# A change to a kernel

A Trainium2 kernel in raw Bass. Each change is traced through the code before it is run; then its result is given, and at the end why.

## The inputs

From the reference program:

~~~python
D_MODEL = 1024
BATCH = 1
SEQ = 128
DEPTH = 2
DEC_BATCH = 1
DEC_SEQ = 512
PAST_LEN = 128
GRID_W = 64
N_MIXERS = 4
DEEPNORM_ALPHA = (2.0 * DEPTH) ** 0.25
DEEPNORM_BETA = (8.0 * DEPTH) ** -0.25
ADA_CHUNKS = 6
NORM_EPS = 1e-5
M_HEADS = 4
M_DK = 128
M_DV = 256
M_CHUNK = 64
M_FGATE_BIAS = 3.0
G_HEADS = 4
G_DK = 128
G_DV = 256
G_GATE_RANK = 16
G_GATE_NORM = 16.0
G_CHUNK = 32
NA_HEADS = 16
NA_HD = 64
NA_ROWS = 8
NA_COLS = 16
NA_BAND = 2 * NA_COLS
NA_NCB = GRID_W // NA_COLS
MLA_HEADS = 16
MLA_Q_LORA = 512
MLA_KV_LORA = 256
MLA_NOPE = 64
MLA_ROPE = 32
MLA_VD = 64
ROPE_BASE = 10000.0
Q_BLOCK = 128
PEER_HEADS = 8
PEER_NKEYS = 128
PEER_EXPERTS = PEER_NKEYS * PEER_NKEYS
PEER_KDIM = 256
PEER_HALF = PEER_KDIM // 2
PEER_TOPK = 16
PEER_TBLOCK = 128
kernel_name = 'hybrid_diffusion_trunk_step'
~~~

The reference program's inputs, by name, type and shape:

~~~text
x_prompt: float32 [1, 128, 1024]
x_sample: float32 [1, 512, 1024]
c: float32 [1, 1024]
c_ctx: float32 [1024]
state_mlstm_C: float32 [1, 2, 4, 128, 256]
state_mlstm_n: float32 [1, 2, 4, 128]
state_mlstm_m: float32 [1, 2, 4]
state_gla_S: float32 [1, 2, 4, 128, 256]
cache_na_k: float32 [1, 128, 16, 64]
cache_na_v: float32 [1, 128, 16, 64]
cache_mla_ckv: float32 [1, 128, 256]
cache_mla_kpe: float32 [1, 128, 32]
ada_w: float32 [2, 1024, 6144]
ada_b: float32 [2, 6144]
ln_mix_g: float32 [2, 1024]
ln_mix_b: float32 [2, 1024]
ln_ffn_g: float32 [2, 1024]
ln_ffn_b: float32 [2, 1024]
mlstm_w_in: float32 [1024, 3088]
mlstm_b_gate: float32 [16]
mlstm_norm_w: float32 [1024]
mlstm_w_out: float32 [1024, 1024]
gla_w_in: float32 [1024, 3104]
gla_w_gate2: float32 [2, 16, 512]
gla_b_gate2: float32 [2, 512]
gla_norm_w: float32 [256]
gla_w_out: float32 [1024, 1024]
na_w_in: float32 [1024, 3072]
na_rpb: float32 [16, 15, 31]
na_w_out: float32 [1024, 1024]
mla_w_in: float32 [1024, 800]
mla_q_norm: float32 [512]
mla_w_qup: float32 [512, 1536]
mla_kv_norm: float32 [256]
mla_w_kvup: float32 [256, 2048]
mla_w_out: float32 [1024, 1024]
peer_w_q: float32 [2, 1024, 2048]
peer_subkeys: float32 [2, 8, 2, 128, 128]
peer_u: float32 [2, 16384, 1024]
peer_v: float32 [2, 16384, 1024]
~~~

## The kernel

This version passes the check below. Parts that the changes do not touch are left out, as marked.

~~~python
from contextlib import ExitStack
import numpy as np
import concourse.bass as bass
from concourse import mybir
F32 = mybir.dt.float32
U32 = mybir.dt.uint32
ALU = mybir.AluOpType
ACT = mybir.ActivationFunctionType
AX = mybir.AxisListType
P = 128
D = 1024
KD = D // P
HALF = 512
SEQ, DEC_SEQ = 128, 512
NT = (SEQ + DEC_SEQ) // P
# ... lines 16 to 19 left out
NH, DK, DV = 4, 128, 256
# ... lines 21 to 24 left out
EH, TOPK, NKEYS = 8, 16, 128
# ... lines 26 to 43 left out
    at, where = 0, {}
# ... lines 45 to 50 left out
def allocate(nc, ctx, const_cols):
    m = Mem()
    def sb(name, shape, dt=F32):
        return ctx.enter_context(nc.sbuf_tensor(name, shape, dt))
    m.X = sb("X", [P, NT, D])
    m.mod = sb("mod", [P, 3, 2, D])
    m.lnw = sb("lnw", [P, 2, D])
    m.cst = sb("cst", [P, const_cols])
    m.big = sb("big", [P, 2 * RING * D])
    m.wrk = sb("wrk", [P, 14336])
    m.W = m.wrk[:, 0:8192].rearrange("p (s k n) -> p s k n", s=2, k=KD)
    m.hT = m.wrk[:, 8192:13312].rearrange("p (t k n) -> p t k n", t=NT, k=KD)
    m.H = m.wrk[:, 8192:13312].rearrange("p (t n) -> p t n", t=NT)
    m.y = sb("y", [P, D])
    m.yT = sb("yT", [P, KD, P])
# ... lines 66 to 73 left out
    m.ps = ctx.enter_context(nc.psum_tensor("ps", [P, 8, HALF], F32))
# ... lines 75 to 77 left out
class Stage:
    def __init__(self, nc, name):
        self.nc, self.name, self.sems, self.ctx = nc, name, [], ExitStack()
    def sem(self, name):
        self.sems.append(self.nc.alloc_semaphore(f"{self.name}_{name}"))
        return self.sems[-1]
# ... lines 84 to 92 left out
FIRST = 2 * D // HALF
# ... lines 94 to 102 left out
        w_full = [st.sem(f"w_full{g}") for g in range(FIRST)]
        ps_full, row_done, c_loaded, c_step, stored, stream_in, cleared, bias_in, next_in = (
            st.sem(n) for n in ("ps_full", "row_done", "c_loaded", "c_step", "stored", "stream_in", "cleared",
                                "bias_in", "next_in"))
        slot = [m.big[:, g * KD * HALF:(g + 1) * KD * HALF].rearrange("p (k n) -> p k n", k=KD) for g in range(FIRST)]
        rows = m.scr[:, 0:FIRST * P]
# ... lines 109 to 163 left out
def project_and_rows(nc, m, a):
# ... lines 165 to 167 left out
    flat = lambda x: x.rearrange("p a n -> p (a n)")
# ... lines 169 to 171 left out
    KV, KH, SLOTS = 6, 3, 3
# ... lines 173 to 182 left out
    def at(parts, j):
        for x, first, n in parts:
            if first <= j < first + n:
                return x[:, (j - first) * P:(j - first + 1) * P]
    def spans(parts):
        for x, first, n in parts:
            layer, g = tasks[first]
            yield x, layer, slice(g * HALF, (g + n) * HALF)
    after_unit = lambda j: -(-(320 + 87 * j) // 69)
    with Stage(nc, "proj0") as st:
        w_full = [st.sem("w_full0"), st.sem("w_full1")]
        rows_in = [st.sem("rows_in_prompt"), st.sem("rows_in_latents")]
# ... lines 195 to 203 left out
        def _(sp):
            for c in range(2):
                for n in (1, 0):
                    row = a["rows"][0, c, n * D:(n + 1) * D]
                    sp.dma_start(m.mod[:, n, c, :], row.partition_broadcast(P)).then_inc(rows_in[c], 16)
            sp.dma_start(wg, w[:, :, NP_:NP_ + G]).then_inc(wg_full, 16)
            def load_rows_of(j):
                layer, g = tasks[j]
# ... lines 212 to 240 left out
        def _(dve):
# ... lines 242 to 255 left out
            def accumulate(j):
                if j >= 2:
                    dve.wait_ge(row_full, j - 1)
                for k in range(KV):
# ... lines 260 to 262 left out
                    for c in range(2):
                        part, weight = slot[i % SLOTS][:, k % KH, :], m.silu_c[:, k, c:c + 1]
                        if k == 0:
                            ins = dve.tensor_scalar(acc[j % 2][c], part, weight, None, ALU.mult)
                        else:
                            dve.wait_ge(acc_done, (j * KV + k - 1) * 2 + c + 1)
                            ins = dve.scalar_tensor_tensor(out=acc[j % 2][c], in0=part, scalar=weight, in1=acc[j % 2][c],
# ... lines 270 to 286 left out
        def _(pe):
            def transpose(t):
                pe.wait_ge(modulated, t * 2 + 2)
                if t > 0:
                    pe.wait_ge(copied, t)
                for k in range(KD):
                    tr = pe.transpose(m.ps[:, 5 + k // 4, (k % 4) * P:(k % 4 + 1) * P], m.y[:, k * P:(k + 1) * P],
                                      m.ident)
                tr.then_inc(transposed, 1)
# ... lines 296 to 329 left out
            done = 0
# ... lines 331 to 345 left out
        def _(act):
            def copy(t):
                act.wait_ge(transposed, t + 1)
                act.copy(flat(m.hT[:, t]), flat(m.ps[:, 5:7, :])).then_inc(copied, 1)
# ... lines 350 to 363 left out
    m.ident = view("ident")
# ... lines 365 to 379 left out
        self.sem, self.steps = sem, steps.split()
    def at(self, i, step):
        return i * len(self.steps) + self.steps.index(step) + 1
# ... lines 383 to 388 left out
def mlstm_scan(nc, m, a):
    FW, BW = 0, 1
    base = [m.wrk[:, 0:8192], m.mod[:].rearrange("p a c n -> p (a c n)")]
    at = [0]
# ... lines 393 to 415 left out
    with Stage(nc, "mlstm") as st:
# ... lines 417 to 478 left out
                    act.wait_ge(dve_[d].sem, dve_[d].at(i, "shifted"))
# ... lines 480 to 493 left out
        def _(pe):
# ... lines 495 to 498 left out
            def rows(i):
# ... lines 500 to 502 left out
            def round_(i, at_end=False):
                first = is_first(i)
                tiles = tiles_of(pe, i)
                for d in range(2):
# ... lines 507 to 511 left out
                    for n in range(2):
                        for h in range(NH):
                            tr = pe.transpose(bank(d, n)[:, h * P:(h + 1) * P],
# ... lines 515 to 526 left out
                for d in range(2):
                    pe.wait_ge(dve_[d].sem, dve_[d].at(i, "S"))
                    for h in range(NH):
                        tr = pe.transpose(bank(d, 0)[:, h * P:(h + 1) * P], E[d][:, h * P:(h + 1) * P], m.ident)
                    tr.then_inc(pe_[d].sem, 1)
                    for h in range(NH):
                        tr = pe.transpose(bank(d, 1)[:, h * P:(h + 1) * P], qs[d][:, h * P:(h + 1) * P], m.ident)
# ... lines 534 to 569 left out
        def _(dve):
# ... lines 571 to 590 left out
            def round_(i, at_end=False):
                first = is_first(i)
                tiles = tiles_of(dve, i)
# ... lines 594 to 596 left out
                    dve.wait_ge(ahead_pe[d].sem, ahead_pe[d].at(i, "rows"))
# ... lines 598 to 687 left out
NORM = "st0 st1 mv eps rstd centred gained"
def layer_norm(nc, dve, m, order, act_order, i, y, out, ready, passed, rows=None):
    stats, mv, rs = m.stat[:, 0:12], m.stat[:, 12:14], m.stat[:, 14:15]
    own = lambda step: dve.wait_ge(order.sem, order.at(i, step))
    rows = m.lnw if rows is None else rows
# ... lines 693 to 709 left out
def layer_norm_sqrt(act, m, order, act_order, i):
    act.wait_ge(order.sem, order.at(i, "eps"))
    act.activation(m.stat[:, 14:15], m.stat[:, 14:15], ACT.Sqrt).then_inc(act_order.sem, 1)
def mixer_output(nc, m, a, layer):
    w = a[("mlstm_w_out", "gla_w_out")[layer]].rearrange("(k p) n -> p k n", p=P)
    norm_w = a[("mlstm_norm_w", "gla_norm_w")[layer]]
    W = m.wrk[:, 0:KD * D].rearrange("p (k n) -> p k n", k=KD)
# ... lines 717 to 721 left out
    with Stage(nc, f"out{layer}") as st:
# ... lines 723 to 726 left out
        passed, norm_loaded, next_in = (st.sem(n) for n in ("passed", "norm_loaded", "next_in"))
# ... lines 728 to 730 left out
        def _(sp):
# ... lines 732 to 737 left out
            for n in (1, 0):
                for c in range(2):
                    row = a["rows"][layer, c, (3 + n) * D:(4 + n) * D]
# ... lines 741 to 748 left out
        def _(pe):
            def tile(t):
                first = is_first(t)
                pe.wait_ge(head.sem, head.at(t, "gated"))
                if not first:
                    pe.wait_ge(copied, t)
                for k in range(KD):
                    tr = pe.transpose(m.ps[:, k // 4, (k % 4) * P:(k % 4 + 1) * P], m.y[:, k * P:(k + 1) * P], m.ident)
                tr.then_inc(transposed, 1)
                if not first:
                    pe.wait_ge(rest.sem, rest.at(t - 1, "scaled"))
# ... lines 760 to 790 left out
        def _(dve):
            def head_norm(t):
# ... lines 793 to 803 left out
                dve.scalar_tensor_tensor(out=var, in0=var, scalar=float(layer == 1), in1=mv[:, :, 1], op0=ALU.mult,
                                         op1=ALU.add).then_inc(head.sem, 1)
                own("ms")
                dve.tensor_scalar(var, var, EPS, None, ALU.add).then_inc(head.sem, 1)
# ... lines 808 to 812 left out
                for h in range(NH):
                    y = m.y[:, h * DV:(h + 1) * DV]
                    if layer == 0:
                        ins = dve.tensor_scalar(y, hh(h), mv[:, h, 0:1], var[:, h:h + 1], ALU.subtract, ALU.mult)
                    else:
                        ins = dve.tensor_scalar(y, hh(h), var[:, h:h + 1], None, ALU.mult)
                    ins.then_inc(head.sem, 1)
# ... lines 820 to 825 left out
            def residual(t, c):
                dve.wait_ge(product, t + 1)
                if not is_first(t):
                    dve.wait_ge(rest.sem, rest.at(t - 1, "done"))
                dve.tensor_tensor(z, m.ps[:, 2:4, :].rearrange("p b n -> p (b n)"), m.mod[:, 2, c, :],
                                  ALU.mult).then_inc(rest.sem, 1)
                dve.wait_ge(rest.sem, rest.at(t, "scaled"))
                dve.scalar_tensor_tensor(out=z, in0=m.X[:, t, :], scalar=ALPHA, in1=z, op0=ALU.mult,
                                         op1=ALU.add).then_inc(rest.sem, 1)
# ... lines 835 to 843 left out
def load_rows(sp, m, a, layer, first, which, ln, sem, rows=None):
    for n in which:
        for c in range(2):
            row = a["rows"][layer, c, (first + n) * D:(first + n + 1) * D]
            sp.dma_start(m.mod[:, n, c, :], row.partition_broadcast(P)).then_inc(sem, 16)
    for n, name in enumerate(("g", "b")):
        sp.dma_start((m.lnw if rows is None else rows)[:, n, :], a[f"ln_{ln}_{name}"][layer].partition_broadcast(P)).then_inc(sem, 16)
ROUTE = ("mx0 mx1 ix0 ix1 cut0 cut1 mxb0 mxb1 ixb0 ixb1 idxf0 idxf cand mxc ixc cutc mxd neg ixd "
         "row col rc hot picked pair expert rsum gate")
# ... lines 853 to 865 stand in the diff
    return m.route_gate[:, (ROUTED + j) * TOPK:(ROUTED + j + 1) * TOPK]
def deferred_tile(m):
    return row_of(m.big, 2)
# ... lines 869 to 891 stand in the diff
    u, v = (a[name].rearrange("l e n -> (l e) n") for name in ("peer_u", "peer_v"))
    flat = lambda x: x.rearrange("p a n -> p (a n)")
    wq, sk = query_weights(m), sub_keys(m)
    ring_u = [row_of(m.wrk, r) for r in range(RU)]
    ring_v = [m.lnw[:, 0], m.lnw[:, 1], row_of(m.big, 14), row_of(m.big, 5)] + \
# ... lines 897 to 905 stand in the diff
        at[0] += n
        return m.qk[:, at[0] - n:at[0]]
    qh = [m.qhT[:, 0], m.qhT[:, 1]]
# ... lines 909 to 919 left out
    xm_ps = flat(m.ps[:, 4:6, :])
    three = lambda ap: ap.rearrange("p (a b) -> p a b", b=TOPK)
    four = lambda ap: ap.rearrange("p (c a b) -> p c a b", c=2, b=TOPK)
    sum_bank = lambda i: 6 * (i // 2 % 2)
# ... lines 924 to 930 stand in the diff
        route_pe = Order(st.sem("route_pe"), "qh scores")
        prep = Order(st.sem("prep"), "scaled shifted")
        gelu = Order(st.sem("gelu"), "sq cubic arg half weight")
        gelu_act = Order(st.sem("gelu_act"), "tanh")
        fin = Order(st.sem("fin"), NORM + " done")
# ... lines 936 to 941 stand in the diff
        rows_in, used_u, used_v, diagonals, summed, xT_done, xT_copied, passed, gather_passed, shown = (
            st.sem(n) for n in ("rows_in", "used_u", "used_v", "diagonals", "summed", "xT_done",
                                "xT_copied", "passed", "gather_passed", "shown"))
        block = st.block()
        @block.sync
        def _(sp):
            load_rows(sp, m, a, layer, 3, (2,), "ffn", rows_in, ln_rows)
            for n in range(1, EH // 2):
                for e in range(2):
# ... lines 951 to 956 stand in the diff
                    sp.wait_ge(fin.sem, fin.at(k, "done"))
                    sp.dma_start(y, m.X[:, t, :]).then_inc(stored, 16)
# ... lines 959 to 979 stand in the diff
                    for k in range(KD):
                        mm = pe.matmul(m.ps[:, 2, p * P:(p + 1) * P], wq[e][:, k, p * P:(p + 1) * P], xT[t][:, k, :],
                                       start=k == 0, stop=k == KD - 1)
                mm.then_inc(route_pe.sem, 1)
            def scores(R):
                pe.wait_ge(act_qh.sem, act_qh.at(R, "qh"))
                if R >= 1:
                    pe.wait_ge(act_scores.sem, act_scores.at(R - 1, "scores"))
                for p in range(2):
                    mm = pe.matmul(m.ps[:, 3, p * P:(p + 1) * P], qh[R % 2][:, p * P:(p + 1) * P],
                                   sk[:, routes[R][0], p * NKEYS:(p + 1) * NKEYS], start=True, stop=True)
                mm.then_inc(route_pe.sem, 1)
            def sum_v(i, r):
# ... lines 993 to 997 left out
                for h in range(2):
                    mm = pe.matmul(m.ps[:, b + h, :], diag[r], ring_v[r % RV][:, h * HALF:(h + 1) * HALF],
                                   start=r == 0 and i % 2 == 0, stop=r == on_pe(i) - 1 and i % 2 == 1)
                mm.then_inc(used_v, 1)
            def group(i):
# ... lines 1003 to 1008 stand in the diff
                        scores(coming[0])
                    if r == 10 and len(coming) == 2:
                        queries(coming[1])
                    if r == 14 and len(coming) == 2:
                        scores(coming[1])
            transpose(0)
            for R in range(2):
                queries(R)
                scores(R)
# ... lines 1018 to 1020 left out
            scores(2)
            pe.wait_ge(xT_copied, NT)
            for i in range(N):
# ... lines 1024 to 1033 stand in the diff
            def copy_scores(R):
                act.wait_ge(route_pe.sem, route_pe.at(R, "scores"))
                if R >= 1:
                    act.wait_ge(route.sem, route.at(R - 1, "cut1"))
                act.copy(s, m.ps[:, 3, 0:2 * NKEYS]).then_inc(act_scores.sem, 1)
# ... lines 1039 to 1041 left out
            def show_tile(p):
                if p >= 1:
                    act.wait_ge(used_u, p * 2 * TOPK)
                act.copy(xm_ps, xm[tile(2 * p)]).then_inc(shown, 1)
            def diagonal(i):
                act.wait_ge(gelu.sem, gelu.at(i, "weight"))
                for r in range(on_pe(i)):
                    if i >= 1:
                        act.wait_ge(used_v, (i - 1) * TOPK + r + 1)
                    act.activation(diag[r], m.ident, ACT.Copy, scale=wv[i % 2][:, r:r + 1]).then_inc(diagonals, 1)
            def group(i):
# ... lines 1053 to 1055 left out
                now = period_routes[i]
                coming = period_routes[i + 1] if i + 1 < N else []
                if i % 2 == 0 and i >= 2 and last_pair[tile(i - 2)] == i // 2 - 1 and tile(i - 2) in finished:
                    layer_norm_sqrt(act, m, fin, fin_act, finished.index(tile(i - 2)))
                if len(now) == 2:
                    copy_scores(now[1])
                if coming:
                    copy_queries(coming[0])
                if now:
                    exp(now[0])
                if coming:
                    copy_scores(coming[0])
                if len(now) == 2:
                    exp(now[1])
                if len(coming) == 2:
# ... lines 1071 to 1076 stand in the diff
            act.wait_ge(prep.sem, prep.at(0, "shifted"))
            show_tile(0)
            copy_queries(1)
            copy_xT(1)
            copy_xT(2)
            exp(0)
            copy_scores(1)
            copy_xT(3)
            copy_xT(4)
            copy_queries(2)
            exp(1)
# ... lines 1088 to 1094 stand in the diff
                if i >= 1 or r >= RU:
                    pool.wait_ge(used_u, i * TOPK + r + 1 - RU)
                pool.sem_inc(gather_passed, 1)
                pool.indirect_dma_start(ring_u[r % RU], None, u, bass.IndirectOffsetOnAxis(
                    ap=expert_slot(m, slot_at[work[i]])[:, r:r + 1], axis=0)).then_inc(landed_u[r % RU], 16)
            def row_v(i, r):
                if i >= 1 or r >= RV:
                    pool.wait_ge(used_v, i * TOPK + r + 1 - RV)
                elif r == 4:
                    pool.wait_ge(prep.sem, prep.at(NT - 1, "shifted"))
                pool.sem_inc(gather_passed, 1)
                pool.indirect_dma_start(ring_v[r % RV], None, v, bass.IndirectOffsetOnAxis(
                    ap=expert_slot(m, slot_at[work[i]])[:, r:r + 1], axis=0)).then_inc(landed_v[r % RV], 16)
# ... lines 1108 to 1118 left out
            for r in range(HALF_ROWS, TOPK):
                row_v(0, r)
                row_u(1, r)
            for i in range(1, N - 1):
                routed(i + 1)
                for r in range(TOPK):
                    row_v(i, r)
# ... lines 1126 to 1145 stand in the diff
                def own(step):
                    dve.wait_ge(route.sem, route.at(R, step))
                if k == 0:
                    dve.wait_ge(act_scores.sem, act_scores.at(R, "scores"))
# ... lines 1150 to 1152 left out
                elif k == 1:
# ... lines 1154 to 1210 left out
                elif k == 12:
                    own("picked")
                    dve.tensor_reduce(three(pair), four(hot), AX.X, ALU.add).then_inc(route.sem, 1)
                    own("pair")
                    dve.scalar_tensor_tensor(out=expert_slot(m, slot), in0=half(pair, 0), scalar=float(NKEYS),
                                             in1=half(pair, 1), op0=ALU.mult, op1=ALU.add).then_inc(route.sem, 1)
# ... lines 1217 to 1221 left out
            def dot(i, r):
# ... lines 1223 to 1225 left out
                dve.wait_ge(landed_u[r % RU], (i * 2 + r // RU + 1) * 16)
                dve.scalar_tensor_tensor(out=ring_u[r % RU], in0=ring_u[r % RU], scalar=1.0, in1=xm_ps, op0=ALU.mult,
                                         op1=ALU.mult, accum_out=act_u[i % 2][:, r:r + 1]).then_inc(used_u, 1)
            def gelu_argument(i):
                own, b = lambda step: dve.wait_ge(gelu.sem, gelu.at(i, step)), i % 2
                dve.wait_ge(used_u, (i + 1) * TOPK)
                dve.tensor_tensor(t1[b], act_u[b], act_u[b], ALU.mult).then_inc(gelu.sem, 1)
                own("sq")
                dve.tensor_scalar(t1[b], t1[b], 0.044715, 1.0, ALU.mult, ALU.add).then_inc(gelu.sem, 1)
                own("cubic")
                dve.tensor_tensor(t1[b], t1[b], act_u[b], ALU.mult).then_inc(gelu.sem, 1)
            def gelu_weight(i):
                b = i % 2
                dve.wait_ge(gelu_act.sem, gelu_act.at(i, "tanh"))
                dve.scalar_tensor_tensor(out=wv[b], in0=tanh[b], scalar=1.0, in1=act_u[b], op0=ALU.add, op1=ALU.mult)\
                    .then_inc(gelu.sem, 1)
                dve.wait_ge(gelu.sem, gelu.at(i, "half"))
                dve.tensor_tensor(wv[b], wv[b], gate_slot(m, slot_at[work[i]]), ALU.mult).then_inc(gelu.sem, 1)
            def tail_sum():
                for k in range(HALF_ROWS):
                    weight = wv[(N - 1) % 2][:, HALF_ROWS + k:HALF_ROWS + k + 1]
# ... lines 1247 to 1256 stand in the diff
                t, b = tile(2 * p), sum_bank(2 * p)
                last = p == N // 2 - 1
                dve.wait_ge(used_v, (p + 1) * 2 * TOPK - (HALF_ROWS if last else 0))
                dve.wait_ge(summed, p + NT)
                sums = flat(m.ps[:, b:b + 2, :])
                if last:
                    dve.wait_ge(tail_done, HALF_ROWS)
                    dve.tensor_tensor(tail_acc, sums, tail_acc, ALU.add).then_inc(tail_done, 1)
                    dve.wait_ge(tail_done, HALF_ROWS + 1)
                    sums = tail_acc
                dve.tensor_tensor(gated, sums, m.mod[:, 2, min(t, 1), :], ALU.mult).then_inc(gate_sums.sem, 1)
                dve.wait_ge(gate_sums.sem, gate_sums.at(p, "gated"))
                dve.tensor_tensor(m.X[:, t, :], m.X[:, t, :], gated, ALU.add).then_inc(summed, 1)
                if last_pair[t] == p and t in finished:
                    k = finished.index(t)
                    dve.wait_ge(summed, NT + p + 1)
# ... lines 1273 to 1278 stand in the diff
                if now:
                    route_piece(now[0], 0)
                gelu_weight(i)
                done = 1
                for r in range(TOPK):
                    if i + 1 < N:
# ... lines 1285 to 1296 stand in the diff
                dot(0, r)
                if r < 14:
                    route_piece(1, r)
# ... lines 1300 to 1307 stand in the diff
                period(i)
            tail_sum()
            add_sums(N // 2 - 1)
class Beside:
    def __init__(self, m, st, first, ring_u, ring_v):
        self.m, self.first, self.ring_u, self.ring_v = m, first, ring_u, ring_v
        self.landed_u = [st.sem(f"landed_u{r}") for r in range(len(ring_u))]
        self.landed_v = [st.sem(f"landed_v{r}") for r in range(len(ring_v))]
        self.used_u, self.used_v, self.gather_passed = (st.sem(n) for n in ("used_u", "used_v", "gather_passed"))
        self.gelu = Order(st.sem("gelu"), "sq cubic arg half weight")
        self.gelu_act = Order(st.sem("gelu_act"), "tanh")
        self.xm, self.acc = deferred_tile(m), m.diag[:]
        at = 2 * ROUTED * TOPK
        four = [m.route_gate[:, at + n * 2 * TOPK:at + (n + 1) * 2 * TOPK] for n in range(4)]
        self.act_u, self.tanh_u, self.wv, self.t1 = ([x[:, 0:TOPK], x[:, TOPK:2 * TOPK]] for x in four)
    def gather(self, pool, u, v):
        ru, rv = len(self.ring_u), len(self.ring_v)
        def row_u(i):
            if i >= ru:
                pool.wait_ge(self.used_u, i + 1 - ru)
            pool.sem_inc(self.gather_passed, 1)
            pool.indirect_dma_start(self.ring_u[i % ru], None, u, bass.IndirectOffsetOnAxis(
                ap=expert_slot(self.m, SLOTS_OWN + self.first + i // TOPK)[:, i % TOPK:i % TOPK + 1], axis=0)) \
                .then_inc(self.landed_u[i % ru], 16)
# ... lines 1332 to 1347 left out
    def rows(self, dve):
        def dot(i):
            b, r = i // TOPK % 2, i % TOPK
            n = i % len(self.ring_u)
            dve.wait_ge(self.landed_u[n], (i // len(self.ring_u) + 1) * 16)
            dve.scalar_tensor_tensor(out=self.ring_u[n], in0=self.ring_u[n], scalar=1.0, in1=self.xm, op0=ALU.mult,
                                     op1=ALU.mult, accum_out=self.act_u[b][:, r:r + 1]).then_inc(self.used_u, 1)
        def argument(j):
            own, b = lambda step: dve.wait_ge(self.gelu.sem, self.gelu.at(j, step)), j % 2
            dve.wait_ge(self.used_u, (j + 1) * TOPK)
            dve.tensor_tensor(self.t1[b], self.act_u[b], self.act_u[b], ALU.mult).then_inc(self.gelu.sem, 1)
            own("sq")
            dve.tensor_scalar(self.t1[b], self.t1[b], 0.044715, 1.0, ALU.mult, ALU.add).then_inc(self.gelu.sem, 1)
            own("cubic")
            dve.tensor_tensor(self.t1[b], self.t1[b], self.act_u[b], ALU.mult).then_inc(self.gelu.sem, 1)
        def weights(j):
# ... lines 1364 to 1370 left out
            dve.wait_ge(self.gelu.sem, self.gelu.at(j, "weight"))
        def sum_v(i):
            weight = self.wv[i // TOPK % 2][:, i % TOPK:i % TOPK + 1]
            n = i % len(self.ring_v)
            dve.wait_ge(self.landed_v[n], (i // len(self.ring_v) + 1) * 16)
            if i == 0 and self.first == 0:
                ins = dve.tensor_scalar(self.acc, self.ring_v[n], weight, None, ALU.mult)
            else:
                if i > 0:
                    dve.wait_ge(self.used_v, i)
                ins = dve.scalar_tensor_tensor(out=self.acc, in0=self.ring_v[n], scalar=weight, in1=self.acc,
                                               op0=ALU.mult, op1=ALU.add)
            ins.then_inc(self.used_v, 1)
# ... lines 1384 to 1390 left out
        for j in range(PER_STAGE):
            weights(j)
            for r in range(TOPK):
# ... lines 1394 to 1396 left out
                if i < PER_STAGE * TOPK:
                    dot(i)
                    yield
                    if i % TOPK == TOPK - 1:
# ... lines 1401 to 1406 stand in the diff
    u, v = (a[name].rearrange("l e n -> (l e) n") for name in ("peer_u", "peer_v"))
    BANKS = 5
    K, c = len(tiles), min(tiles[0], 1)
    flat = lambda x: x.rearrange("p a n -> p (a n)")
    wg = flat(m.yT[:])[:, 0:KD * 32].rearrange("p (k g) -> p k g", k=KD)[:, :, 0:G]
    TANH_AFTER = [3, 9, 15]
    with Stage(nc, f"proj1_{K}") as st:
        w_full = [st.sem("w_full0"), st.sem("w_full1")]
        rows_in, wg_full, ps_full, ps_read, modulated, transposed, copied = (
            st.sem(n) for n in ("rows_in", "wg_full", "ps_full", "ps_read", "modulated", "transposed", "copied"))
        if together:
            beside = Beside(m, st, 0,
                            [m.lnw[:, 0], m.lnw[:, 1], row_of(m.big, 0), row_of(m.big, 1), m.mod[:, 2, 0], m.mod[:, 2, 1]],
                            [row_of(m.wrk, 8), row_of(m.big, 15), row_of(m.qk, 0), row_of(m.qk, 1), row_of(m.wrk, 13)])
# ... lines 1421 to 1433 stand in the diff
            @block.gpsimd
            def _(pool):
                beside.gather(pool, u, v)
# ... lines 1437 to 1443 stand in the diff
                    dve.wait_ge(transposed, k)
                dve.scalar_tensor_tensor(out=m.y[:], in0=m.mod[:, 1, c, :], scalar=1.0, in1=m.X[:, t, :], op0=ALU.add,
# ... lines 1446 to 1453 stand in the diff
        def _(pe):
            def transpose(k):
                pe.wait_ge(modulated, k * 2 + 2)
                if k > 0:
                    pe.wait_ge(copied, k)
                for n in range(KD):
# ... lines 1460 to 1471 stand in the diff
                if i >= BANKS:
                    pe.wait_ge(ps_read, i - BANKS + 1)
                for k in range(KD):
                    mm = pe.matmul(m.ps[:, i % BANKS, :], m.hT[:, t, k, :], m.W[:, g % 2, k, :],
                                   start=k == 0, stop=k == KD - 1)
                mm.then_inc(ps_full, 1)
            pe.wait_ge(wg_full, 16)
            for t in tiles:
                for k in range(KD):
                    mm = pe.matmul(m.ps[:, 7, t * G:(t + 1) * G], m.hT[:, t, k, :], wg[:, k, :],
                                   start=k == 0, stop=k == KD - 1)
            mm.then_inc(ps_full, 1)
        @block.scalar
        def _(act):
# ... lines 1486 to 1495 stand in the diff
                               ACT.Copy if g < NG - 2 else ACT.Silu).then_inc(ps_read, 1)
                if together and i in TANH_AFTER:
                    beside.tanh(act, TANH_AFTER.index(i))
            act.wait_ge(ps_full, NG * K + 1)
            first, last = tiles[0], tiles[-1] + 1
            act.copy(m.gates[:, first:last, 0:G],
                     m.ps[:, 7, first * G:last * G].rearrange("p (t g) -> p t g", t=K)).then_inc(ps_read, 1)
# ... lines 1503 to 1505 left out
def gla_scan(nc, m, a, rounds):
    base = [m.wrk[:, 0:8192], m.mod[:].rearrange("p a c n -> p (a c n)")]
    at = [0]
# ... lines 1509 to 1539 left out
    with Stage(nc, f"gla{len(rounds)}") as st:
# ... lines 1541 to 1548 left out
        if latents:
            beside = Beside(m, st, PER_STAGE, [m.lnw[:, 0], m.lnw[:, 1], row_of(m.big, 0), row_of(m.big, 1)],
                            [row_of(m.wrk, 8), row_of(m.wrk, 6), row_of(m.qk, 0), row_of(m.qk, 1)])
            fin = Order(st.sem("fin"), "gated added " + NORM + " done")
            fin_act = Order(st.sem("fin_act"), "sqrt")
# ... lines 1554 to 1639 left out
        def _(pe):
# ... lines 1641 to 1649 left out
            def round_(i, last=False):
                tiles = tiles_at(i)
                for d, t in enumerate(tiles):
                    if not is_first(i):
                        pe.wait_ge(dve_[d].sem, dve_[d].at(i - 1, "S3"))
                    for n in range(2):
                        for h in range(NH):
                            tr = pe.transpose(bank(d, n)[:, h * P:(h + 1) * P],
# ... lines 1658 to 1680 left out
                for d in range(2):
                    pe.wait_ge(dve_[d].sem, dve_[d].at(i, "A"))
                    for h in range(NH):
                        tr = pe.transpose(bank(d, 1)[:, h * P:(h + 1) * P], A[d][:, h * P:(h + 1) * P], m.ident)
# ... lines 1685 to 1711 left out
        def _(dve):
# ... lines 1713 to 1725 left out
            def round_(i, last=False):
                tiles = tiles_at(i)
# ... lines 1728 to 1730 left out
                for d in range(2):
# ... lines 1732 to 1739 left out
                    for j in range(NB):
                        kb = heads(KB[d][:, j * HALF:(j + 1) * HALF])[:, :, keys(d, j)]
                        src = heads(bcS[d])[:, :, keys(d, j)]
                        if before(d, j) is None:
                            ins = dve.tensor_scalar(kb, src, -1.0, None, ALU.mult)
                        else:
                            edge = heads(bcS[d])[:, :, before(d, j):before(d, j) + 1]
                            ins = dve.tensor_tensor(kb, edge.to_broadcast([P, NH, src.shape[2]]), src, ALU.subtract)
# ... lines 1748 to 1791 left out
            rows = beside.rows(dve) if latents else iter(())
# ... lines 1793 to 1807 left out
                dve.wait_ge(fin.sem, fin.at(0, "gated"))
# ... lines 1809 to 1815 left out
        for layer in range(LAYERS):
# ... lines 1817 to 1853 left out
~~~

## The check

Each version is built for the chip and then run in the instruction-level simulator with its race detector on. The run must end, and the outputs must be finite and agree with the reference within bounds. A version can fail by a data race, a semaphore race, a deadlock, NaN or inf, wrong values, a read of memory that it has not written, or a refusal by the build. The simulator fills memory that was never written with NaN and refuses most reads of bytes that still belong to an earlier tile.

## Change 1, to the kernel above

~~~diff
--- before.py
+++ after.py
@@ -853,13 +853,14 @@
 DEFERRED = [(h, 0) for h in range(2, EH)]
 PER_STAGE = len(DEFERRED) // 2
 SLOTS_OWN = 6
+LAST_GROUPS = [(0, 0), (1, 0)]
 def row_of(buf, i):
     return buf[:, i * D:(i + 1) * D]
 def query_weights(m):
     return [m.big[:, 3 * e * D:(3 * e + 2) * D].rearrange("p (k n) -> p k n", k=KD) for e in range(2)]
 def sub_keys(m):
     return m.big[:, 6 * D:8 * D].rearrange("p (g n) -> p g n", g=EH)
-ROUTED = SLOTS_OWN + len(DEFERRED)
+ROUTED = SLOTS_OWN + len(DEFERRED) + len(LAST_GROUPS)
 def expert_slot(m, j):
     return m.route_gate[:, j * TOPK:(j + 1) * TOPK].bitcast(U32)
 def gate_slot(m, j):
@@ -869,23 +870,25 @@
 def peer(nc, m, a, layer):
     RU = RV = 8
     HALF_ROWS = TOPK // 2
-    deferred = DEFERRED if layer == 0 else []
-    segments = [[(h + e, t) for t in range(NT) for e in range(2) if (h + e, t) not in deferred]
-                for h in range(0, EH, 2)]
-    work = [g for segment in segments for g in segment]
+    leads = layer == 0
+    deferred, last_groups = (DEFERRED, LAST_GROUPS) if leads else ([], [])
+    early = deferred + last_groups
+    order = [1, 2, 3, 4, 0] if leads else list(range(NT))
+    segments = [[(h + e, t) for t in order for e in range(2) if (h + e, t) not in early] for h in range(0, EH, 2)]
+    work = [g for segment in segments for g in segment] + last_groups
     N = len(work)
     first_of = [work.index(segment[0]) for segment in segments]
     extra_at = {}
-    for j, g in enumerate(deferred):
-        extra_at[first_of[g[0] // 2] + 1 + 3 * (j % 2)] = g
+    for g in early:
+        extra_at[first_of[g[0] // 2] + 1 + 3 * (g[0] % 2)] = g
     routes, period_routes = list(work[0:2]), []
     for i in range(N):
-        now = work[i + 2:i + 3] + ([extra_at[i]] if i in extra_at else [])
-        period_routes.append([routes.index(g) if g in routes else len(routes) + now.index(g) for g in now])
+        now = [g for g in work[i + 2:i + 3] if g not in early] + ([extra_at[i]] if i in extra_at else [])
+        period_routes.append([len(routes) + n for n in range(len(now))])
         routes += now
     route_of = [routes.index(g) for g in work]
-    slot_at = {g: SLOTS_OWN + j for j, g in enumerate(deferred)}
-    slot_at.update({g: i % SLOTS_OWN for i, g in enumerate(work)})
+    slot_at = {g: i % SLOTS_OWN for i, g in enumerate(work)}
+    slot_at.update({g: SLOTS_OWN + j for j, g in enumerate(early)})
     turn_of = lambda R: routes[R][0] // 2
     last_use = {(turn_of(R), routes[R][0] % 2): R for R in range(len(routes))}
     w_q = a["peer_w_q"][layer].rearrange("(k p) n -> p k n", p=P)
@@ -897,9 +900,13 @@
              [m.mod[:, n, c, :] for n in range(2) for c in range(2)]
     xm = [deferred_tile(m)] + [row_of(m.wrk, 7 + t) for t in range(1, NT)]
     xT = [row_of(m.big, 8 + t).rearrange("p (k n) -> p k n", k=KD) for t in range(NT - 1)] + [m.yT[:]]
-    gated = row_of(m.wrk, 12)
+    gated = row_of(m.big, 15)
     ln_rows = m.big[:, 12 * D:14 * D].rearrange("p (a n) -> p a n", a=2)
-    tail_acc = row_of(m.big, 3)
+    tail_ring = [row_of(m.big, j) for j in (0, 1, 3, 4, 10, 11, 12, 13)] if leads else ring_u
+    tail_acc = flat(m.yT[:]) if leads else row_of(m.big, 3)
+    next_mod = [row_of(m.big, 6 + n) for n in range(2)]
+    next_y = [row_of(m.big, 8 + n) for n in range(2)]
+    next_w = a["gla_w_in"].rearrange("(k p) n -> p k n", p=P)
     diag = [x[:, r * P:(r + 1) * P] for x in (m.y, m.diag) for r in range(KD)]
     at = [0]
     def small(n):
@@ -924,7 +931,9 @@
     on_pe = lambda i: HALF_ROWS if i == N - 1 else TOPK
     tile = lambda i: work[i][1]
     last_pair = {work[i][1]: i // 2 for i in range(N)}
-    finished = [t for t in range(NT) if last_pair[t] >= N // 2 - NT]
+    finished = [t for t in order if t not in [g[1] for g in deferred]]
+    NEXT_AFTER = {N - 2: {5: 0, 9: 1}, N - 1: {1: 2, 4: 3}} if leads else {}
+    NEXT_TURNED = {N - 2: {8: 0, 12: 1}, N - 1: {2: 2, 5: 3}} if leads else {}
     with Stage(nc, f"peer{layer}") as st:
         route = Order(st.sem("route"), ROUTE)
         act_qh, act_scores, act_exp = (Order(st.sem(f"act_{n}"), n) for n in ("qh", "scores", "exp"))
@@ -936,6 +945,8 @@
         gate_sums = Order(st.sem("gate_sums"), "gated")
         fin_act = Order(st.sem("fin_act"), "sqrt")
         stored, tail_done = st.sem("stored"), st.sem("tail_done")
+        next_rows, next_in, next_ready, next_turned, next_copied = (
+            st.sem(n) for n in ("next_rows", "next_in", "next_ready", "next_turned", "next_copied"))
         w_full = [st.sem("w_full0"), st.sem("w_full1")]
         landed_u = [st.sem(f"landed_u{r}") for r in range(RU)]
         landed_v = [st.sem(f"landed_v{r}") for r in range(RV)]
@@ -951,6 +962,15 @@
                     sp.wait_ge(route_pe.sem, route_pe.at(last_use[n - 1, e], "qh"))
                     sp.dma_start(wq[e], w_q[:, :, (n * 2 + e) * 2 * P:(n * 2 + e + 1) * 2 * P]).then_inc(w_full[e], 16)
             sp.wait_ge(rows_in, 16 * 4)
+            if leads:
+                sp.wait_ge(route_pe.sem, route_pe.at(len(routes) - 1, "scores"))
+                for n in (1, 0):
+                    row = a["rows"][layer + 1, 1, n * D:(n + 1) * D]
+                    sp.dma_start(next_mod[n], row.partition_broadcast(P)).then_inc(next_rows, 16)
+                for b in range(2):
+                    sp.wait_ge(used_u, N * TOPK - 4 * (1 - b))
+                    sp.dma_start(m.W[:, b], next_w[:, :, b * HALF:(b + 1) * HALF]).then_inc(next_in, 16)
+                sp.wait_ge(next_in, 32)
             if layer == LAYERS - 1:
                 for k, t in enumerate(finished):
                     y = a["y_prompt"][0] if t == 0 else a["y_sample"][0, (t - 1) * P:t * P, :]
@@ -959,21 +979,32 @@
                 sp.wait_ge(stored, 16 * NT)
         @block.tensor
         def _(pe):
-            def transpose(t):
-                pe.wait_ge(prep.sem, prep.at(t, "shifted"))
-                if t >= 2:
-                    pe.wait_ge(xT_copied, t - 1)
+            def transpose(n):
+                t = order[n]
+                pe.wait_ge(prep.sem, prep.at(n, "shifted"))
+                if n >= 2:
+                    pe.wait_ge(xT_copied, n - 1)
                 for k in range(KD):
-                    tr = pe.transpose(m.ps[:, 6 * (t % 2) + k // 4, (k % 4) * P:(k % 4 + 1) * P],
+                    tr = pe.transpose(m.ps[:, 6 * (n % 2) + k // 4, (k % 4) * P:(k % 4 + 1) * P],
                                       xm[t][:, k * P:(k + 1) * P], m.ident)
                 tr.then_inc(xT_done, 1)
+            def turn_next(n):
+                pe.wait_ge(next_ready, 2 * (n + 1))
+                if n == 0:
+                    pe.wait_ge(act_scores.sem, act_scores.at(len(routes) - 1, "scores"))
+                else:
+                    pe.wait_ge(next_copied, n)
+                for k in range(KD):
+                    tr = pe.transpose(m.ps[:, 2 + k // 4, (k % 4) * P:(k % 4 + 1) * P],
+                                      next_y[n % 2][:, k * P:(k + 1) * P], m.ident)
+                tr.then_inc(next_turned, 1)
             def queries(R):
                 h, t = routes[R]
                 e = h % 2
                 if h >= 2:
                     pe.wait_ge(w_full[e], h // 2 * 16)
                 if h < 2:
-                    pe.wait_ge(xT_copied, t + 1)
+                    pe.wait_ge(xT_copied, order.index(t) + 1)
                 if R >= 1:
                     pe.wait_ge(act_qh.sem, act_qh.at(R - 1, "qh"))
                 for p in range(2):
@@ -1003,6 +1034,8 @@
                 coming = period_routes[i + 1] if i + 1 < N else []
                 for r in range(on_pe(i)):
                     sum_v(i, r)
+                    if r in NEXT_TURNED.get(i, {}):
+                        turn_next(NEXT_TURNED[i][r])
                     if r == 3 and len(coming) >= 1:
                         queries(coming[0])
                     if r == 7 and len(coming) >= 1:
@@ -1024,10 +1057,13 @@
                 group(i)
         @block.scalar
         def _(act):
-            def copy_xT(t):
-                act.wait_ge(xT_done, t + 1)
-                b = 6 * (t % 2)
-                act.copy(flat(xT[t]), flat(m.ps[:, b:b + 2, :])).then_inc(xT_copied, 1)
+            def copy_xT(n):
+                act.wait_ge(xT_done, n + 1)
+                b = 6 * (n % 2)
+                act.copy(flat(xT[order[n]]), flat(m.ps[:, b:b + 2, :])).then_inc(xT_copied, 1)
+            def copy_next(n):
+                act.wait_ge(next_turned, n + 1)
+                act.copy(flat(m.hT[:, n + 1]), flat(m.ps[:, 2:4, :])).then_inc(next_copied, 1)
             def copy_queries(R):
                 act.wait_ge(route_pe.sem, route_pe.at(R, "qh"))
                 act.copy(qh[R % 2], m.ps[:, 2, 0:2 * P]).then_inc(act_qh.sem, 1)
@@ -1071,6 +1107,8 @@
                     copy_queries(coming[1])
                 if i % 2 == 0 and i + 2 < N:
                     show_tile(i // 2 + 1)
+                for n in NEXT_TURNED.get(i, {}).values():
+                    copy_next(n)
             copy_xT(0)
             copy_queries(0)
             copy_scores(0)
@@ -1088,7 +1126,8 @@
             copy_scores(2)
             for i in range(N):
                 group(i)
-            layer_norm_sqrt(act, m, fin, fin_act, len(finished) - 1)
+            if not leads:
+                layer_norm_sqrt(act, m, fin, fin_act, len(finished) - 1)
         @block.gpsimd
         def _(pool):
             def row_u(i, r):
@@ -1126,20 +1165,24 @@
                     row_u(i + 1, r)
             for r in range(HALF_ROWS):
                 row_v(N - 1, r)
-                pool.wait_ge(used_u, (N - 1) * TOPK + HALF_ROWS + r + 1)
+                if not leads:
+                    pool.wait_ge(used_u, (N - 1) * TOPK + HALF_ROWS + r + 1)
+                elif r == 0:
+                    pool.wait_ge(fin.sem, fin.at(len(finished) - 1, "done"))
                 pool.sem_inc(gather_passed, 1)
-                pool.indirect_dma_start(ring_u[r], None, v, bass.IndirectOffsetOnAxis(
+                pool.indirect_dma_start(tail_ring[r], None, v, bass.IndirectOffsetOnAxis(
                     ap=expert_slot(m, slot_at[work[N - 1]])[:, HALF_ROWS + r:HALF_ROWS + r + 1], axis=0)) \
                     .then_inc(landed_u[r], 16)
         @block.vector
         def _(dve):
             half = lambda x, p: x[:, p * TOPK:(p + 1) * TOPK]
             key = lambda x, p: x[:, p * NKEYS:(p + 1) * NKEYS]
-            def prepare(t):
+            def prepare(n):
+                t = order[n]
                 c = min(t, 1)
                 dve.scalar_tensor_tensor(out=xm[t], in0=m.mod[:, 1, c, :], scalar=1.0, in1=m.X[:, t, :], op0=ALU.add,
                                          op1=ALU.mult).then_inc(prep.sem, 1)
-                dve.wait_ge(prep.sem, prep.at(t, "scaled"))
+                dve.wait_ge(prep.sem, prep.at(n, "scaled"))
                 dve.tensor_tensor(xm[t], xm[t], m.mod[:, 0, c, :], ALU.add).then_inc(prep.sem, 1)
             def route_piece(R, k):
                 slot = slot_at[routes[R]]
@@ -1247,10 +1290,10 @@
                     dve.wait_ge(landed_u[k], (N * 2 + 1) * 16)
                     if k == 0:
                         dve.wait_ge(gelu.sem, gelu.at(N - 1, "weight"))
-                        ins = dve.tensor_scalar(tail_acc, ring_u[k], weight, None, ALU.mult)
+                        ins = dve.tensor_scalar(tail_acc, tail_ring[k], weight, None, ALU.mult)
                     else:
                         dve.wait_ge(tail_done, k)
-                        ins = dve.scalar_tensor_tensor(out=tail_acc, in0=ring_u[k], scalar=weight, in1=tail_acc,
+                        ins = dve.scalar_tensor_tensor(out=tail_acc, in0=tail_ring[k], scalar=weight, in1=tail_acc,
                                                        op0=ALU.mult, op1=ALU.add)
                     ins.then_inc(tail_done, 1)
             def add_sums(p):
@@ -1273,6 +1316,17 @@
                     if k > 0:
                         dve.wait_ge(fin.sem, fin.at(k - 1, "done"))
                     layer_norm(nc, dve, m, fin, fin_act, k, m.X[:, t, :], m.X[:, t, :], None, passed, ln_rows)
+            def modulate_next(n):
+                t, y = n + 1, next_y[n % 2]
+                if n == 0:
+                    dve.wait_ge(next_rows, 32)
+                if n >= 2:
+                    dve.wait_ge(next_turned, n - 1)
+                dve.wait_ge(fin.sem, fin.at(finished.index(t), "done"))
+                dve.scalar_tensor_tensor(out=y, in0=next_mod[1], scalar=1.0, in1=m.X[:, t, :], op0=ALU.add,
+                                         op1=ALU.mult).then_inc(next_ready, 1)
+                dve.wait_ge(next_ready, 2 * n + 1)
+                dve.tensor_tensor(y, y, next_mod[0], ALU.add).then_inc(next_ready, 1)
             def period(i):
                 now = period_routes[i]
                 gelu_argument(i)
@@ -1285,12 +1339,14 @@
                         dot(i + 1, r)
                     if r == 2 and i % 2 == 0 and i >= 2:
                         add_sums(i // 2 - 1)
+                    if r in NEXT_AFTER.get(i, {}):
+                        modulate_next(NEXT_AFTER[i][r])
                     for _ in range(len(now)):
                         if done < 14 * len(now):
                             route_piece(now[done // 14], done % 14)
                             done += 1
-            for t in range(3):
-                prepare(t)
+            for n in range(3):
+                prepare(n)
             for k in range(14):
                 route_piece(0, k)
             for r in range(TOPK):
@@ -1300,8 +1356,9 @@
                 if r in (0, 2):
                     prepare(3 + r // 2)
                 if r >= 4 and r % 2 == 0 and r < 4 + 2 * NT:
-                    t = (r - 4) // 2
-                    dve.wait_ge(prep.sem, prep.at(t, "scaled"))
+                    n = (r - 4) // 2
+                    t = order[n]
+                    dve.wait_ge(prep.sem, prep.at(n, "scaled"))
                     dve.tensor_scalar(m.X[:, t, :], m.X[:, t, :], ALPHA, None, ALU.mult).then_inc(summed, 1)
             dve.wait_ge(rows_in, 16 * 4)
             for i in range(N):
@@ -1401,6 +1458,7 @@
                         argument(i // TOPK)
 def project_second(nc, m, a, tiles):
     layer, together = 1, len(tiles) > 1
+    in_place = 2 if together else 0
     w_in = a["gla_w_in"]
     G = w_in.shape[1] - NP_
     w = w_in.rearrange("(k p) n -> p k n", p=P)
@@ -1421,13 +1479,15 @@
         block = st.block()
         @block.sync
         def _(sp):
-            for n in (1, 0):
-                row = a["rows"][layer, c, n * D:(n + 1) * D]
-                sp.dma_start(m.mod[:, n, c, :], row.partition_broadcast(P)).then_inc(rows_in, 16)
+            if not together:
+                for n in (1, 0):
+                    row = a["rows"][layer, c, n * D:(n + 1) * D]
+                    sp.dma_start(m.mod[:, n, c, :], row.partition_broadcast(P)).then_inc(rows_in, 16)
             for g in range(NG):
                 if g >= 2:
                     sp.wait_ge(ps_full, (g - 1) * K)
-                sp.dma_start(m.W[:, g % 2], w[:, :, g * HALF:(g + 1) * HALF]).then_inc(w_full[g % 2], 16)
+                if g >= in_place:
+                    sp.dma_start(m.W[:, g % 2], w[:, :, g * HALF:(g + 1) * HALF]).then_inc(w_full[g % 2], 16)
                 if g == 1:
                     sp.dma_start(wg, w[:, :, NP_:NP_ + G]).then_inc(wg_full, 16)
         if together:
@@ -1437,7 +1497,7 @@
         @block.vector
         def _(dve):
             rows = beside.rows(dve) if together else iter(())
-            for k, t in enumerate(tiles):
+            for k, t in enumerate([] if together else tiles):
                 if k == 0:
                     dve.wait_ge(rows_in, 32)
                 else:
@@ -1446,8 +1506,6 @@
                                          op1=ALU.mult).then_inc(modulated, 1)
                 dve.wait_ge(modulated, k * 2 + 1)
                 dve.tensor_tensor(m.y[:], m.y[:], m.mod[:, 0, c, :], ALU.add).then_inc(modulated, 1)
-                for _ in range(3):
-                    next(rows, None)
             for _ in rows:
                 pass
         @block.tensor
@@ -1460,12 +1518,13 @@
                     tr = pe.transpose(m.ps[:, 5 + n // 4, (n % 4) * P:(n % 4 + 1) * P], m.y[:, n * P:(n + 1) * P],
                                       m.ident)
                 tr.then_inc(transposed, 1)
-            transpose(0)
+            if not together:
+                transpose(0)
             for i in range(NG * K):
                 g, t = i // K, tiles[i % K]
-                if i % K == 0:
-                    pe.wait_ge(w_full[g % 2], (g // 2 + 1) * 16)
-                if g == 0:
+                if i % K == 0 and g >= in_place:
+                    pe.wait_ge(w_full[g % 2], ((g - in_place) // 2 + 1) * 16)
+                if g == 0 and not together:
                     if i + 1 < K:
                         transpose(i + 1)
                     pe.wait_ge(copied, i + 1)
@@ -1486,10 +1545,11 @@
             def copy(k):
                 act.wait_ge(transposed, k + 1)
                 act.copy(flat(m.hT[:, tiles[k]]), flat(m.ps[:, 5:7, :])).then_inc(copied, 1)
-            copy(0)
+            if not together:
+                copy(0)
             for i in range(NG * K):
                 g, t = i // K, tiles[i % K]
-                if g == 0 and i + 1 < K:
+                if g == 0 and i + 1 < K and not together:
                     copy(i + 1)
                 act.wait_ge(ps_full, i + 1)
                 act.activation(m.proj[:, t, g * HALF:(g + 1) * HALF], m.ps[:, i % BANKS, :],
~~~

### Trace

1. The diff, in order.
- `LAST_GROUPS`, `ROUTED` 12 to 14: slots of `m.route_gate`, and the base of `Beside`'s views.
- Lists: `order`, `early`, `segments`, `extra_at`, `period_routes`, `slot_at`.
- Buffers: `gated` to big row 15, `tail_ring` to big rows 0, 1, 3, 4, 10 to 13, `tail_acc` to `m.yT`, `next_mod` big rows 6 and 7, `next_y` rows 8 and 9.
- `finished`, `NEXT_AFTER`, `NEXT_TURNED`; semaphores `next_*`.
- SP: next modulation rows, and two loads into `m.W`.
- PE: `transpose(n)`, `turn_next` in banks 2 and 3; the `queries` wait.
- ACT: `copy_xT(n)`, `copy_next` into `m.hT`; the last sqrt made conditional.
- Pool: tail gathers lose the per-row `used_u` wait and gain one `fin` wait at r = 0.
- DVE: `prepare(n)`, `tail_sum`, `modulate_next`, scaling in `order`.
- `project_second`: with `together`, no modulation, transposes or first two weight loads.

2. Lists for layer 0. `early` holds all eight groups of tile 0. Each segment has 4 tiles times 2 = 8 groups, so `work` has 32 + 2 = 34 and N = 34. `first_of` is 0, 8, 16, 24. `extra_at` has keys 9, 12, 17, 20, 25, 28, then 1 and 4 for (0,0) and (1,0), all distinct. Period 0 routes work[2], period 1 routes work[3] and (0,0), period 29 routes work[31], and periods 30 to 33 route none. Routes total 32 + 8 = 40. Groups 32 and 33 use slots 12 and 13, inside 14. The size of `m.route_gate` is in left-out lines. The lists are consistent.

3. Start. `transpose(0)` takes tile 1, and routes 0 and 1 are (0,1) and (1,1), waiting `xT_copied` 1. Route 2 is (0,2), waiting 2. `show_tile(0)` reads xm[1] after `prep.at(0, "shifted")`, which now means tile 1. Indices agree with `order`.

4. Finished tiles. Tiles 1 to 4 have last pairs 12 to 15, handled by `add_sums` at periods 26, 28, 30, 32. The sqrt calls on ACT fall in groups 26, 28, 30, 32, so four norms meet four sqrts, and skipping the trailing one matches tile 0 not being in `finished`. For layer 1, `order` is natural and all five remain.

5. Is `modulate_next` able to deadlock with `turn_next`? DVE makes n = 0 at period 32 r = 5 and n = 1 at r = 9. PE needs `next_ready` 2 after sum_v(32,8) and 4 after sum_v(32,12). DVE at r = 9 needs row_u(33,9), which follows row_v(32,9), which needs `used_v` 32*16+2, that is sum_v(32,1). That is before PE's first stop. In group 33, n = 2 waits `next_turned` 1 and n = 3 waits 2, both from group 32; ACT copies 2 and 3 after its eight diagonals. No cycle in these lines.

6. Banks and buffers of the new path. Group 32 sums in banks 0 and 1, pair 15 in 6 and 7, xm in 4 and 5; banks 2 and 3 wait for the last `scores` copy, which ACT makes after the last `qh` copy. `next_mod` replaces the sub keys after the last `scores`. `next_y` replaces xT[0] and xT[1] behind `next_rows` 32, hence behind all queries. `copy_next` writes wrk rows 9 to 12: xm[2] to xm[4] are last read by `show_tile(15)` in ACT group 28, and row 12 no longer holds `gated`. Big row 15 has no other user in the printed lines of `peer`.

7. Do the early weight loads overwrite live ring rows? `m.W[:, 0]` is wrk rows 0 to 3. SP waits `used_u` 544-4 = 540 = 33*16+12, meaning dot(33,11), the last on slot 3. `m.W[:, 1]` waits 544. Since the tail rows left `ring_u`, both closes hold.

8. Tail gathers, memory side. Big rows 12 and 13 are `ln_rows`, last read before the fourth norm is done, which `fin.at(3, "done")` orders. Rows 0, 1, 3, 4, 10 and 11 are read by queries, all complete by route 39, before that norm. `tail_acc` in `m.yT` is written after `gelu` weight 33, also late. The memory is free.

9. Tail gathers, semaphore side. They still end in `.then_inc(landed_u[r], 16)`. The preceding user of `landed_u[0]` is row_u(33,8), whose reader waits `(33*2 + 1 + 1)*16` = 1088 in dot(33,8). The tail row brings 1088 to 1104, the value `(N*2+1)*16` = 69*16 in `tail_sum`. The removed `pool.wait_ge(used_u, (N-1)*TOPK+HALF_ROWS+r+1)` for r = 0 was 537, exactly completion of dot(33,8). Does another wait replace it?

10. Pool's waits before tail row 0: row_u(33,15) needs `used_u` 33*16+8 = 536, so dot(33,7). row_v(33,0) needs `used_v` 33*16-7 = 521, so sum_v(32,8). That sum needs row_v(32,8), which Pool issues before row_u(33,8), and diagonal (32,8), from `gelu_weight(32)` at the start of the period. The `fin` wait is met by `add_sums(15)` at period 32 r = 2, after dot(33,2). None includes dot(33,8) or the landing of row_u(33,8).

11. Later rows. Row_v(33,7) needs `used_v` 528, all of group 32; PE passed `turn_next(1)` there, needing DVE r = 9, so dot(33,9). Tail row 7 shares `landed_u[7]` with row_u(33,15), read by dot(33,15). Again unordered. For r = 1, the earlier reader is dot(33,9), and row_v(33,1) needs sum_v(32,9), which only follows DVE r = 5. At least rows 0, 1 and 7 have two gathers outstanding on one semaphore.

12. Can queue order settle this? The Trainium skill's DMA page says two DMAs in flight sharing one semaphore can fill each other's count, and that DMAs are not ordered by being on one queue. So the wait for 1088 can be met partly by the tail row's increments while row_u(33,8) has not fully landed, and dot(33,8) would then read `ring_u[0]` early. Each other ring use in the printed code waits for the reader before reusing the semaphore.

13. `project_second` for tiles 1 to 4. g = 2 waits `w_full[0]` (0//2+1)*16 = 16 and g = 3 waits `w_full[1]` 16, with g = 0 and 1 in place from `m.W`. `m.hT` tiles 1 to 4 are rows 9 to 12, and beside's rings use wrk rows 8 and 13, so nothing overlaps. `next_rows`, `next_in` and `next_copied` reach their totals in the earlier stage.

14. Weighing. Lists, banks, buffers and the deadlock question close. The one fault is the lost ordering between DVE's wait for 1088 on `landed_u` and the tail gather's increment of the same semaphore, absent on every schedule as a happens-before relation. It should be reported as a semaphore race, at the end of layer 0's `peer`. The associated early read of ring data is only its possible consequence.

Verdict before the run: it fails with a semaphore race (chance of passing: 12 in 100).

### Result

The version failed with a semaphore race.

~~~text
SemaphoreRace: Pool (I-13509) increments semaphore 120:peer0_landed_u0 from 1088 to 1104 and is not ordered after DVE (I-17550)'s wait for it >= 1088, which can be met by Pool (I-13429) (incremented it to 1088) and also by this update: on hardware the wait may pass after either.
~~~

## Trying a fix

Steps 9 to 12 found this: `peer0_landed_u0` is `landed_u[0]`; I-13429 is `row_u(33, 8)`, I-17550 the wait for 1088 in `dot(33, 8)`, I-13509 tail row 0 reaching 1104. Separate tail semaphores keep the early gathers, which restored `used_u` waits would delay.

~~~diff
--- before.py
+++ after.py
@@ -951,4 +951,5 @@
         landed_u = [st.sem(f"landed_u{r}") for r in range(RU)]
         landed_v = [st.sem(f"landed_v{r}") for r in range(RV)]
+        landed_tail = [st.sem(f"landed_tail{r}") for r in range(HALF_ROWS)]
         rows_in, used_u, used_v, diagonals, summed, xT_done, xT_copied, passed, gather_passed, shown = (
             st.sem(n) for n in ("rows_in", "used_u", "used_v", "diagonals", "summed", "xT_done",
@@ -1173,5 +1174,5 @@
                 pool.indirect_dma_start(tail_ring[r], None, v, bass.IndirectOffsetOnAxis(
                     ap=expert_slot(m, slot_at[work[N - 1]])[:, HALF_ROWS + r:HALF_ROWS + r + 1], axis=0)) \
-                    .then_inc(landed_u[r], 16)
+                    .then_inc(landed_tail[r], 16)
         @block.vector
         def _(dve):
@@ -1288,5 +1289,5 @@
                 for k in range(HALF_ROWS):
                     weight = wv[(N - 1) % 2][:, HALF_ROWS + k:HALF_ROWS + k + 1]
-                    dve.wait_ge(landed_u[k], (N * 2 + 1) * 16)
+                    dve.wait_ge(landed_tail[k], 16)
                     if k == 0:
                         dve.wait_ge(gelu.sem, gelu.at(N - 1, "weight"))
~~~

Each tail semaphore gets one gather and one wait for 16, so no tail increment can meet a wait in `dot`. All eight rows are covered, in both layers; layer 1 keeps its `used_u` waits for the ring memory. The risks are eight more semaphores per `peer` stage, which likely fit if the stage releases them, and a fault that the race hid in left-out lines. Steps 6 to 8 and 13 make the latter less likely. Chance of passing: 80 in 100.

The patched version passed the check.

The run confirms that the tail gathers' own counts remove the race and that the added semaphores fit; the patched version was not run on a chip. The patch cures the fault and gives up only eight semaphores per `peer` stage. In layer 1 the retained `used_u` wait already ordered the shared count, so the split was not needed there. Whether a stage releases its semaphores, the condition that the forecast names, stands in left-out lines.

## Why change 1 failed

The rule comes from the message and from the Trainium skill's DMA page: with two DMAs in flight on one semaphore, the later one's engine completions can fill the earlier one's count. Before the change, Pool's wait on `used_u` put each tail gather after the reader of its ring row. Layer 0 now skips that wait, so on a chip `dot(33, 8)` could read partly stale rows of `ring_u[0]`. That harm is possible but not run.

The trace in hindsight. The trace's forecast was right, and steps 9 and 10 decided it.

Step 11 stops at "At least rows 0, 1 and 7". Recounted, all eight are exposed: tail row r waits through row_v(33, r) for sum_v(32, 8 + r), which forces DVE no further than `dot(33, 5)` for rows 0 to 4 and `dot(33, 9)` for rows 5 to 7. Pool's earlier wait in row_u(33, 15) adds only `dot(33, 7)`. The wait that row r's increment can meet early is the one in `dot(33, 8 + r)`, which is later in every case, and nothing orders the row after the landing of row_u(33, 8 + r) either.

Step 5's "after its eight diagonals" rests on left-out lines of the ACT `group`. The patched version keeps the new lists, banks, early `m.W` loads and `turn_next` path, and the check raises nothing there.

To carry over. When a change moves a DMA's destination to fresh memory and drops the wait on the old buffer's reader, check whether the DMA still increments the old buffer's semaphore, because that wait also kept two DMAs from being in flight on it.
